# A change to a kernel

A Trainium2 kernel in raw Bass. Each change is traced through the code before it is run; then its result is given, and at the end why.

## The inputs

From the reference program:

~~~python
D_MODEL = 1024
BATCH = 1
SEQ = 256
DEPTH = 2
N_HEADS_A = 8
HEAD_DIM_A = 64
KV_LATENT = 256
IDX_HEADS = 8
IDX_DIM = 64
TOPK_MAX = 256
Q_BLOCK = 128
SSM_D_INNER = 1024
SSM_HEADS = 16
SSM_HEAD_DIM = SSM_D_INNER // SSM_HEADS
SSM_GROUPS = 2
SSM_STATE = 128
SSM_CONV = 4
SSM_CHUNK = 128
SC_WIDTH = D_MODEL
SC_CONV = 3
D_FF = -(-8 * D_MODEL // (3 * 256)) * 256
EPS = 1e-6
A_SIZES = (N_HEADS_A * HEAD_DIM_A, KV_LATENT, IDX_HEADS * IDX_DIM, IDX_DIM, IDX_HEADS)
B_SIZES = (SSM_D_INNER, SSM_D_INNER + 2 * SSM_GROUPS * SSM_STATE, SSM_HEADS)
D_IN_EVEN = sum(A_SIZES) + sum(B_SIZES)
D_OUT_EVEN = N_HEADS_A * HEAD_DIM_A + SSM_D_INNER
DEPTH_2 = 1
NORM_EPS = 1e-6
HG_HEADS = 4
HG_KDIM = 128
HG_VDIM = 128
HG_CHUNK = 64
HG_WIDTH = HG_HEADS * HG_KDIM
ATT_GROUPS = ((128, 1), (512, 4), (2048, 16))
ATT_N_GROUPS = 3
ATT_HEADS_PER_GROUP = 4
ATT_HEAD_DIM = 64
ATT_BLOCK = 128
ATT_WIDTH = ATT_N_GROUPS * ATT_HEADS_PER_GROUP * ATT_HEAD_DIM
PEER_HEADS = 8
def setup_inputs(seed=0):
    out = dict(first_inputs(seed))
    for name, value in second_inputs(seed + 1).items():
        if name != "x":
            out[name + "_2"] = value
    return out
def setup_inputs(seed=0):
    import zlib
    import numpy as np
    out = dict(_drawn_inputs(seed))
    spreads = {}
    factors = {'l0_kv_norm': 4.246,
     'l1_ffn_norm': 2.712,
     'norm1_g_2': 2.761,
     'hg_norm_g_2': 13.186,
     'hg_lb_logits_2': 43.493,
     'q_norm_g_2': 6.319,
     'k_norm_g_2': 25.147,
     'norm2_g_2': 24.288}
    for name, (base, spread) in spreads.items():
        noise = np.random.default_rng([zlib.crc32(name.encode()), seed]).standard_normal(out[name].shape)
        drawn = base * np.exp(spread * noise) if base else spread * noise
        out[name] = __import__('jax').numpy.asarray(drawn.astype(out[name].dtype))
    for name, factor in factors.items():
        out[name] = (out[name] * factor).astype(out[name].dtype)
    return out
~~~

## The kernel

This version passes the check below. Parts that the changes do not touch are left out, as marked.

~~~python
from contextlib import ExitStack
import concourse.bass as bass
import numpy as np
from concourse import mybir
ALU = mybir.AluOpType
ACT = mybir.ActivationFunctionType
AX = mybir.AxisListType
F32 = mybir.dt.float32
F32R = mybir.dt.float32r
U32 = mybir.dt.uint32
P = 128
S = 256
NT = S // P
# ... lines 14 to 31 left out
PEER_H, PEER_K, NKEYS = 8, 16, 128
GATED = 48
EARLY = NKEYS - GATED
BUILD_ITERS = 4
BUILD_UNITS = GATED // BUILD_ITERS
BUILD_GROUPS = S // (4 * BUILD_ITERS)
# ... lines 38 to 49 left out
NVEC = _n
ROW = {}
_n = 0
for _name, _w in (("kv_norm", KV), ("A_log", SSM_H), ("dt_bias", SSM_H), ("D", SSM_H)):
    ROW[_name] = (_n, _n + _w)
    _n += _w
NROW = _n
LATE_SCALE = (0, 1, 2, 3, 5, 6)
SUMS_BEFORE = {1: 0, 2: 1, 3: 2, 5: 3, 6: 5}
SCALED_SUMS = (1, 2, 3)
NTH = {0: 0, 1: 1, 2: 2, 3: 3, 6: 4}
class Phase:
    def __init__(self, name, iters, units, first):
        assert iters == 1 or units % SLOTS == 0
        self.name, self.iters, self.units, self.first = name, iters, units, first
def pipeline_phases(name, n, m, up):
    iters = (n - 1) // m
    left = n - iters * m
    return [(f"{name}_head", 1, up), (f"{name}_loop", iters, m * (up + 1)),
            (f"{name}_tail", 1, (left - 1) * (up + 1) + 1)]
def stream_phases():
    out = [("l0_index", 1, 8),
           ("l0_feature", 1, 16),
           ("l0_z", 1, KC),
           ("l0_out", 1, 12)]
    out += pipeline_phases("ffn0", FC, 4, 2)
    out += pipeline_phases("sc", KC, 2, 3)
    out += pipeline_phases("ffn1", FC, 4, 2)
    out += [("l2_token", 1, KC + 2),
            ("l2_mix", 1, 24),
# ... lines 80 to 86 stand in the diff
        phases[name] = Phase(name, iters, units, first)
        first += iters * units
    return phases, first
PHASES, NUNITS = stream_phases()
def loop_turns(n, m, q):
    return len(range(q, n, m))
def bank_turns():
    out = []
    def norm(n):
        out.extend((f"hT{n}_{j}", (4, 6, 5, 7)[j], 1) for j in range(4))
    def attention(name, n, logit_banks, at, pt, o):
        for i in range(n + 2):
            if i < n:
                for b in range(logit_banks[i]):
                    out.append((f"{name}_s{i}_{b}", at[i % len(at)] + b, 1))
            if 1 <= i <= n:
                for b in range(logit_banks[i - 1]):
                    out.append((f"{name}_pT{i - 1}_{b}", pt + b, 1))
            if i >= 2:
                out.append((f"{name}_o{i - 2}", o[i % len(o)], 1))
    norm(0)
    out += [("rb0", 7, 1), ("idx0", 0, 1), ("idx1", 1, 1), ("idx2", 2, 1), ("ckv0", 3, 1), ("ckv1", 4, 1)]
    out += [("small", 5, 1), ("q0", 6, 1), ("q1", 7, 1)]
    out += [("il0", 0, 1), ("il1", 1, 1), ("il2", 2, 1), ("il3", 5, 1)]
    out += [("cT", 3, 1), ("KT0", 4, 1), ("KT1", 3, 1), ("il4", 0, 1), ("il5", 1, 1), ("V0", 4, 1), ("V1", 3, 1)]
    for i in range(NT * H_A):
        out += [(f"dsa_s{i}", 0, 1), (f"dsa_pT{i}", 4, 1)]
    out += [("dsa_o0", 5, 1), ("dsa_o1", 5, 1)]
    out += [("x0", 6, 6), ("x1", 7, 6)]
    out += [("acs", 1, 1), ("BT", 2, 1), ("cb", 3, 1), ("ab0", 3, 1), ("xsT0", 1, 1), ("xsT2", 2, 1)]
# ... lines 117 to 147 left out
    out += [(f"early{q}", 4 + q, EARLY // 4) for q in range(4)]
    out += [("sel0", 0, 1), ("sel1", 1, 1), ("iota", 1, 1)]
    out += [(f"G{q}", (0, 2, 3, 7)[q], S // 16) for q in range(4)]
    out += [(f"build{q}", 4 + q, GATED // 3) for q in range(3)]
    out += [(f"acc6_{k}", k, 1) for k in range(4)]
    return out
ANNOUNCED_ELSEWHERE = ("idx", "ckv", "q0", "q1", "x0", "x1", "z_", "acc", "ffn0_", "sc_", "ffn1_", "tok", "mix",
                       "gates", "pq", "early", "build", "iota")
def count_turns():
    used, full, at = [0] * 8, [0] * 8, {}
    for name, bank, iters in bank_turns():
        at[name] = (bank, used[bank], full[bank])
        used[bank] += iters
        if not name.startswith(ANNOUNCED_ELSEWHERE):
            full[bank] += iters
    return at
TURNS = count_turns()
def build(nc, stream, x, vec, row, row2, kv_w, br_w, key_w, spill, out):
# ... lines 166 to 170 left out
    with ctx:
# ... lines 172 to 195 left out
        mx8 = sb("mx8", [P, 8])
        A_hi, A_lo = sb("A_hi", [P, 2, S], F32R), sb("A_lo", [P, 2, S], F32R)
# ... lines 198 to 203 left out
        selT = sb("selT", [P, 3, S])
# ... lines 205 to 281 left out
        SEL = c.take(NT * 3 * P, "p (n w c) -> p n w c", n=NT, w=3)
        iota16 = c.take(16)
        assert c.at <= GATED * S
        G = arena[:, 0:NKEYS * S].rearrange("p (i t) -> p i t", t=S)
# ... lines 286 to 304 left out
        def ev(name):
            if name not in events:
                events[name] = sem(name)
            return events[name]
        def number(phase, e, i=0, k=1, more=0):
            p = PHASES[phase]
            return k * (p.first + e) + more if isinstance(i, int) and i == 0 else \
                i * (k * p.units) + (k * (p.first + e) + more)
        def slot(phase, e):
            return (PHASES[phase].first + e) % SLOTS
        def turn_of(phase, e, i=0, more=0):
            p = PHASES[phase]
            return (p.first + e) // SLOTS + more if isinstance(i, int) and i == 0 else \
                i * (p.units // SLOTS) + ((p.first + e) // SLOTS + more)
        def unit_in(phase, e, i=0):
# ... lines 320 to 324 left out
        def unit_used(phase, e, i=0):
            return halves_used, number(phase, e, i, 2, 2)
        def half_slot(phase, e, k):
            return (2 * (PHASES[phase].first + e) + k) % HSLOTS
        def before_turn(name, i=0):
            bank, n, _ = TURNS[name]
            return bank_free[bank], i + n
        def fills(name):
            return bank_full[TURNS[name][0]], 1
        def full(name, i=0):
            bank, _, n = TURNS[name]
            return bank_full[bank], i + (n + 1)
        def frees(name):
            return bank_free[TURNS[name][0]], 1
        def read_out(name, i=0):
            bank, n, _ = TURNS[name]
            return bank_free[bank], i + (n + 1)
        def bank(name):
            return psum[TURNS[name][0]]
        def chunk(j):
            return G[:, j, :] if isinstance(j, int) else G[:, bass.ds(j, 1), :].rearrange("p i t -> p (i t)")
# ... lines 346 to 349 left out
        class Chain:
# ... lines 351 to 358 left out
            def leave(self, iters):
                assert self.n - self.start == self.per, (self.n - self.start, self.per)
                self.n += self.per * (iters - 1)
                self.i = 0
        def over_chunks(eng, name, chunks, m, up, body, chain=None, per=0, second=None):
            iters = (chunks - 1) // m
            body(f"{name}_head", 0, 0, 0, 0, 0)
            with eng.Fori(0, iters) as i:
# ... lines 367 to 372 left out
                if chain:
                    chain.leave(iters)
            for n, j in enumerate(range(iters * m + 1, chunks)):
# ... lines 376 to 378 left out
            if second:
                second(f"{name}_tail", PHASES[f"{name}_tail"].units - 1, 0)
# ... lines 381 to 391 left out
        def _(sp):
# ... lines 393 to 401 left out
            for p in PHASES.values():
                if p.iters == 1:
# ... lines 404 to 410 left out
                elif p.name == "peer_build":
                    for n in range(GATED):
                        i, e = n // BUILD_UNITS, n % BUILD_UNITS
# ... lines 414 to 418 left out
                    for n in range(GATED - SPILL_LAG, GATED):
                        spill_late.append(n)
                elif p.name == "peer_rest":
                    for b in range(STAGED):
                        sp.wait_ge(ev(f"spilled{b}"), 16 * (GATED // STAGED))
                    sp.wait_ge(*full("G3", S // 16 - 1))
                    for n in range(GATED):
# ... lines 426 to 432 left out
                        elif n > SLOTS and n - SLOTS + BACK - 1 < GATED:
                            sp.wait_ge(ev("reweighed"), n - SLOTS)
                            back_one(n - SLOTS + BACK - 1)
                elif p.name == "peer_late":
                    for n in range(EARLY):
# ... lines 438 to 443 left out
                else:
                    with sp.Fori(0, p.iters) as i:
# ... lines 446 to 457 left out
        def _(pool):
# ... lines 459 to 476 left out
            nc.gpsimd.iota(iota128[:], [[1, P]], 0, 0,
# ... lines 478 to 485 left out
            for p in PHASES.values():
                if p.name in ("peer_late", "peer_rest"):
                    continue
                if p.iters == 1:
                    for e in range(p.units):
                        split_unit(p.name, e)
                else:
                    with pool.Fori(0, p.iters) as i:
# ... lines 494 to 504 left out
        def _(pe):
            mm = nc.tensor.matmul
            def transposes(name, blocks):
                pe.wait_ge(*before_turn(name))
                for q, v in enumerate(blocks):
                    last = nc.tensor.transpose(bank(name)[:, q * P:(q + 1) * P], v, ident[:])
                last.then_inc(*fills(name))
# ... lines 512 to 523 left out
            def passes(dst, w, x, start, stop, swap=False):
                for n, (a, b) in enumerate(((w[0], x[0]), (w[1], x[0]), (w[0], x[1]))):
# ... lines 526 to 532 left out
            def feature(dst, phase, e, i=0, after=None, between=None):
                for half in range(2):
                    pe.wait_ge(*half_split(phase, e, i, half))
                    for c in range(4):
                        k = 4 * half + c
                        if after is not None and k % 2 == 0:
                            pe.wait_ge(*read_out(f"hT{after}_{k // 2}"))
# ... lines 540 to 558 left out
            def rows_product(n, phase, e, lhs, first, final, i=0, after=None, opens=False):
                for h in range(2):
                    pe.wait_ge(*half_split(phase, e, i, h))
                    if after is not None:
                        pe.wait_ge(*read_out(after))
# ... lines 564 to 573 left out
            def attention_step(name, i, n, logits, values):
                if i < n:
                    for bk, parts in enumerate(logits(i)):
# ... lines 577 to 595 left out
            def mixer0():
# ... lines 597 to 608 left out
                def index_logits(j):
# ... lines 610 to 612 left out
                    for n, h in enumerate(heads):
# ... lines 614 to 769 left out
                def output(k):
                    lhs = (A_hi[:, k, :], A_lo[:, k, :]) if k < 2 else chunk_of_h(k % 8)
                    after = f"oT{k // 2}" if k < 4 else f"yT{(k - 4) // 2}"
                    rows_product("acc0", "l0_out", k, lhs, k == 0, k == 11, 0, after, k == 0)
# ... lines 774 to 805 left out
            def gated(n, name, chunks, m, nup, up, down):
                iters = (chunks - 1) // m
                up(f"{name}_head", 0, 0, 0, 0)
                spread_scale(n)
                with pe.Fori(0, iters) as i:
# ... lines 811 to 815 left out
                for j in range(iters * m, chunks):
# ... lines 817 to 821 left out
            def ffn(n, name):
# ... lines 823 to 827 left out
                def down(phase, e, q, turn, i, final=False):
                    pe.wait_ge(ev(f"{name}_act"), turn * 4 + (q + 1))
                    rows_product(f"acc{n}", phase, e, (A_hi[:, q % 2, :], A_lo[:, q % 2, :]), False, final, i)
                gated(n, name, FC, 4, 2, up, down)
            def short_conv():
# ... lines 833 to 839 left out
                def down(phase, e, q, turn, i, final=False):
                    pe.wait_ge(ev("sc_act"), turn * 2 + (q + 1))
                    rows_product("acc2", phase, e, (A_hi[:, q % 2, :], A_lo[:, q % 2, :]), False, final, i)
# ... lines 843 to 993 left out
                                      YBT[:, k, :], start=(k == 0), stop=(k == 1))
                    last.then_inc(*fills(f"brb{j}"))
                    if j == 0:
                        for k in range(4):
                            pe.wait_ge(*before_turn(f"acc5_{k}"))
                    if j >= 2:
                        out_rows(j - 2)
                out_rows(2)
                out_rows(3)
            def experts():
                for i in range(2):
                    for q in range(2):
                        pe.wait_ge(*before_turn(f"pq{q}", i))
                        for e in range(2):
                            feature(bank(f"pq{q}")[:, e * S:(e + 1) * S], "peer_q", 2 * q + e, i,
                                    6 if i == q == e == 0 else None)
                spread_scale(6)
                for q in range(2):
                    pe.wait_ge(*read_out(f"pq{q}", 1))
                pe.wait_ge(ev("keys_loaded"), 16)
                for j in range(8):
                    t, h0, half = j // 4, 4 * (j % 4 // 2), slice(64 * (j % 2), 64 * (j % 2) + 64)
                    pe.wait_ge(*before_turn(f"ps{j}"))
                    for n in range(4):
                        h = h0 + n
                        last = mm(bank(f"ps{j}")[:, n * P:(n + 1) * P], QP[half, h, t * P:(t + 1) * P],
                                  keys[half, h * P:(h + 1) * P], start=True, stop=True)
                    last.then_inc(*fills(f"ps{j}"))
                for phase, at in (("peer_early0", 0), ("peer_early1", PHASES["peer_early0"].iters)):
                    with pe.Fori(0, PHASES[phase].iters) as i:
# ... lines 1024 to 1033 stand in the diff
                    pe.wait_ge(ev("one_hot"), i * BUILD_GROUPS + (g + 1))
                    for n in range(4):
                        last = mm(bank(name)[:, n * P:(n + 1) * P], OH1[:, g % 2, n, :], OH2[:, g % 2, n, :],
                                  start=True, stop=True)
                    last.then_inc(*fills(name))
# ... lines 1039 to 1046 stand in the diff
                for phase, at in (("peer_late", 0), ("peer_rest", EARLY)):
                    with pe.Fori(0, PHASES[phase].iters) as i:
                        for q in range(4):
                            pe.wait_ge(ev("late_act"), i * 4 + (at + q + 1))
                            rows_product("acc6", phase, q, (A_hi[:, q % 2, :], A_lo[:, q % 2, :]), False, False, i)
            norm(0)
            mixer0()
            norm(1)
            ffn(1, "ffn0")
            norm(2)
            short_conv()
            norm(3)
            ffn(3, "ffn1")
            norm(5)
            mixer2()
            norm(6)
            experts()
        @block.scalar
        def _(act):
            A = nc.scalar.activation
            chain = Chain(act, scalar_chain)
            def round_unit(phase, e, i=0, halves=range(2)):
                act.wait_ge(*unit_in(phase, e, i))
                for k in halves:
                    if not isinstance(i, int) or 2 * (PHASES[phase].first + e) + k >= HSLOTS:
                        act.wait_ge(halves_used, number(phase, e, i, 2, k + 1 - HSLOTS))
                    A(w_hi[:, half_slot(phase, e, k), :], ring[:, slot(phase, e), k * HALF:(k + 1) * HALF],
                      ACT.Copy).then_inc(rounded, 1)
            def follow(phase, e, i=0, halves=range(2)):
                at = PHASES[phase].first + e + AHEAD + (i * PHASES[phase].units if isinstance(i, int) else 0)
                if at < NUNITS:
                    round_unit(phase, e + AHEAD, i, halves)
# ... lines 1079 to 1081 left out
            def high(n, gain, parts=range(4)):
                for j in parts:
                    act.wait_ge(*full(f"hT{n}_{j}"))
                    A(h_hi[:, 2 * j, :], bank(f"hT{n}_{j}")[:, 0:S], ACT.Copy, scale=vcol(gain, 2 * j))
                    A(h_hi[:, 2 * j + 1, :], bank(f"hT{n}_{j}")[:, S:2 * S], ACT.Copy,
# ... lines 1087 to 1106 left out
            def attention_step(name, i, lg, pt, widths):
# ... lines 1108 to 1112 left out
                if 1 <= i <= n:
                    w = widths[i - 1]
                    for bk in range((w + 511) // 512):
                        act.wait_ge(*full(f"{name}_pT{i - 1}_{bk}"))
                        w1 = min(512, w - 512 * bk)
                        A(pt[:, (i - 1) % 2, 512 * bk:512 * bk + w1], bank(f"{name}_pT{i - 1}_{bk}")[:, 0:w1],
                          ACT.Copy).then_inc(*frees(f"{name}_pT{i - 1}_{bk}"))
            def mixer0():
# ... lines 1121 to 1123 left out
                def index_queries(j):
                    act.wait_ge(*unit_used("l0_index", 2 * j + 1))
                    A(F0[:, 2 * j - 1:2 * j + 1, :], bank(f"idx{j}")[:].rearrange("p (c t) -> p c t", t=S),
                      ACT.Copy).then_inc(*frees(f"idx{j}"))
                def queries(j):
                    act.wait_ge(*unit_used("l0_feature", 2 * j + 1))
                    A(F0[:, 5 + 2 * j:7 + 2 * j, :], bank(f"q{j}")[:].rearrange("p (c t) -> p c t", t=S),
                      ACT.Copy).then_inc(*frees(f"q{j}"))
# ... lines 1132 to 1162 left out
                A(CT.rearrange("p c t -> p (c t)"), bank("cT")[:], ACT.Copy).then_inc(*frees("cT"))
                A(dts[:, 224:256], dts[:, 192:224], ACT.Ln, bias=ones[:, 0:1]).then_inc(ev("dt_log"), 1)
                for m in range(2):
                    act.wait_ge(*full(f"KT{m}"))
                    A(KT[:, 2 * m:2 * m + 2, :], bank(f"KT{m}")[:].rearrange("p (c t) -> p c t", t=S),
                      ACT.Copy).then_inc(*frees(f"KT{m}"))
                relu(4)
                relu(5)
                for t in range(NT):
                    act.wait_ge(*full(f"V{t}"))
                    A(V0[:, t, :], bank(f"V{t}")[:], ACT.Copy).then_inc(*frees(f"V{t}"))
                def attend(i):
                    if i >= 1 and i <= NT * H_A:
                        w = P * ((i - 1) // H_A + 1)
                        act.wait_ge(*full(f"dsa_pT{i - 1}"))
                        A(PT0[:, (i - 1) % 2, 0:w], bank(f"dsa_pT{i - 1}")[:, 0:w],
                          ACT.Copy).then_inc(*frees(f"dsa_pT{i - 1}"))
# ... lines 1180 to 1192 left out
                for u in range(12):
# ... lines 1194 to 1208 left out
                    if u == 6:
                        act.wait_ge(*full("BT"))
                        A(BT, bank("BT")[:, 0:2 * P], ACT.Copy).then_inc(*frees("BT"))
                decay(1)
                conv_silu(2)
                for k in range(KC):
# ... lines 1215 to 1221 left out
                    if k == 4:
                        act.wait_ge(*full("st0"))
                        A(PREV[:, 0, :], bank("st0")[:], ACT.Copy).then_inc(*frees("st0"))
                        decay(3)
                    if k == 5:
                        act.wait_ge(*full("st1"))
                        A(PREV[:, 1, :], bank("st1")[:], ACT.Copy).then_inc(*frees("st1"))
                        act.wait_ge(*full("oT0"))
                        A(A_hi[:], bank("oT0")[:].rearrange("p (c t) -> p c t", t=S), ACT.Copy).then_inc(ev("oT_high"), 1)
# ... lines 1231 to 1251 left out
                def turned(j):
                    act.wait_ge(*full(f"yT{j}"))
                    for c in range(2):
                        ins = A(h_hi[:, (4 + 2 * j + c) % 8, :], bank(f"yT{j}")[:, c * S:(c + 1) * S], ACT.Copy,
# ... lines 1256 to 1260 left out
                A(h_hi[:, 2:4, :], bank("oT1")[:].rearrange("p (c t) -> p c t", t=S), ACT.Copy).then_inc(ev("oT_high"), 1)
# ... lines 1262 to 1286 left out
            def short_conv():
                def body(phase, e, q, turn, i, j):
# ... lines 1289 to 1293 left out
                    A(SCG[:, q, 1, :], bank(f"sc_gate{q}")[:, 0:S], ACT.Copy).then_inc(*frees(f"sc_gate{q}"))
                    follow(phase, e + 2, i)
                over_chunks(act, "sc", KC, 2, 3, body, second=follow)
            def mixer2():
# ... lines 1298 to 1300 left out
                for k in range(4):
                    act.wait_ge(*unit_used("l2_token", KC - 1))
                    A(VT[:, k // 2, (k % 2) * 512:(k % 2 + 1) * 512], bank(f"tok_{k}")[:],
                      ACT.Copy, scale=stat[:, 6 + k // 2:7 + k // 2]).then_inc(*frees(f"tok_{k}"))
# ... lines 1305 to 1307 left out
                for t in range(NT):
                    A(VT[:, t, 1024:1280], bank(f"tok{4 + t}")[:, 0:256], ACT.Copy,
# ... lines 1310 to 1313 left out
                for p in range(12):
# ... lines 1315 to 1329 left out
                    elif p < 10:
                        A(to, v, ACT.Copy)
# ... lines 1332 to 1353 left out
                    if p == 8:
                        for j in range(2):
                            act.wait_ge(*full(f"ksT{j}"))
                            A(KST[:, 4 * j:4 * j + 4, :], bank(f"ksT{j}")[:].rearrange("p (n f) -> p n f", f=P),
                              ACT.Copy).then_inc(*frees(f"ksT{j}"))
# ... lines 1359 to 1361 left out
                for p in range(8):
                    follow("l2_gates", 2 * p)
                    follow("l2_gates", 2 * p + 1)
                    if p < 2:
                        act.wait_ge(*full(f"ho{p}"))
                        A(HT[:, p * 512:(p + 1) * 512], bank(f"ho{p}")[:], ACT.Square)
                        A(HG[:, p * 512:(p + 1) * 512], bank(f"ho{p}")[:], ACT.Copy).then_inc(*frees(f"ho{p}"))
                    if p == 4:
                        act.wait_ge(ev("hss_ms"), 2)
                        A(HT, HT, ACT.Sqrt).then_inc(ev("hss_rms"), 1)
                    attention_step("dil", p, LG1, PT1, DIL_WIDTHS)
                attention_step("dil", NT * 4, LG1, PT1, DIL_WIDTHS)
                act.wait_ge(*full("ybT"))
                A(YBT.rearrange("p c t -> p (c t)"), bank("ybT")[:], ACT.Copy).then_inc(*frees("ybT"))
                for p in range(2):
                    act.wait_ge(*read_out(f"gates{p}", 3))
                for j in range(4):
                    A(F2[:, 24 + 2 * j:26 + 2 * j, :], F2[:, 24 + 2 * j:26 + 2 * j, :], ACT.Sigmoid)
                    A(F2[:, 32 + 2 * j:34 + 2 * j, :], F2[:, 32 + 2 * j:34 + 2 * j, :],
                      ACT.Sigmoid).then_inc(ev("gate_sig"), 1)
                for e in range(8):
                    follow("l2_out", e)
            def experts():
                for i in range(2):
                    for q in range(2):
                        follow("peer_q", 2 * q, i)
                        if i == q == 0:
                            root(6)
                        act.wait_ge(*unit_used("peer_q", 2 * q + 1, i))
                        A(QP[:, bass.ds(i * 4 + 2 * q, 2), :], bank(f"pq{q}")[:].rearrange("p (c t) -> p c t", t=S),
                          ACT.Copy).then_inc(*frees(f"pq{q}"))
                        follow("peer_q", 2 * q + 1, i)
                for j in range(8):
                    act.wait_ge(*full(f"ps{j}"))
# ... lines 1396 to 1431 stand in the diff
                    A(A_hi[:, (q + 1) % 2, :], chunk(i * 4 + (GATED + q + 1)), ACT.Copy).then_inc(ev("late_high"), 1)
                    follow("peer_late", q, i)
                def rest_step(q, i):
                    act.wait_ge(*unit_used("peer_rest", q - 1, i))
                    act.wait_ge(ev("reweighed"), i * 4 + (q + 2))
                    A(A_hi[:, (q + 1) % 2, :], chunk(i * 4 + (q + 1)), ACT.Copy).then_inc(ev("late_high"), 1)
                    follow("peer_rest", q, i)
                with act.Fori(0, late - 1) as i:
                    for q in range(4):
                        late_step(q, i)
                for q in range(3):
                    late_step(q, late - 1)
                act.wait_ge(*unit_used("peer_late", 2, late - 1))
                act.wait_ge(ev("reweighed"), 1)
                A(A_hi[:, 0, :], chunk(0), ACT.Copy).then_inc(ev("late_high"), 1)
                follow("peer_late", 3, late - 1)
                with act.Fori(0, rest - 1) as i:
                    for q in range(4):
                        rest_step(q, i)
                for q in range(3):
                    rest_step(q, rest - 1)
            act.dma_start(vecs[:], vec).then_inc(ev("vecs_loaded"), 16)
            act.wait_ge(ev("ident_made"), 1)
            chain(A(att[:, 0:1], ones[:, 0:1], ACT.Sqrt))
            act.wait_ge(ev("vecs_loaded"), 16)
            high(0, "attn_norm", (0,))
            round_unit("l0_index", 0, 0, (0,))
            high(0, "attn_norm", (1,))
            round_unit("l0_index", 0, 0, (1,))
            high(0, "attn_norm", (2, 3))
# ... lines 1462 to 1476 left out
        def _(dve):
# ... lines 1478 to 1511 left out
            def norm_late(n, gain, nth):
# ... lines 1513 to 1528 left out
                V.memset(mx8[:], 0.0).then_inc(*frees(f"rb{n}"))
# ... lines 1530 to 1541 left out
            def attention_step(name, i, lg, widths, parts, output):
                n = len(widths)
                if i < n:
                    if i >= 2:
                        dve.wait_ge(*full(f"{name}_pT{i - 2}_{(widths[i - 2] + 511) // 512 - 1}"))
                    for bk, segments in enumerate(parts(i)):
# ... lines 1548 to 1563 left out
            def mixer0():
# ... lines 1565 to 1589 left out
                def scores(t):
                    w = (t + 1) * P
                    for j, (t1, heads, name) in enumerate(INDEX_BANKS):
# ... lines 1593 to 1595 left out
                        for n, h in enumerate(heads):
# ... lines 1597 to 1608 left out
                def choose(t, times):
                    w = (t + 1) * P
                    for _ in range(times):
                        chain(V.max(mx8[:], SC[:, t, 0:w]))
                        chain(V.match_replace(SC[:, t, 0:w], mx8[:], SC[:, t, 0:w], MARK))
# ... lines 1614 to 1696 left out
                def gate(n):
# ... lines 1698 to 1702 left out
                    else:
                        dve.wait_ge(ev("z_gate"), t + 1)
                        V.tensor_tensor(y_of(n), y_of(n), bank(f"z_{n}")[:], ALU.mult).then_inc(ev("y_gated"), 1)
                        V.memset(mx8[:, 4 * t:4 * t + 4], 0.0).then_inc(*frees(f"z_{n}"))
# ... lines 1707 to 1717 left out
                def low_attended(j):
                    high, low = ((A_hi[:], A_lo[:]), (h_hi[:, 2:4, :], h_lo[:, 2:4, :]))[j]
# ... lines 1720 to 1799 left out
            def split_product(q, event):
                chain(V.tensor_copy(A_hi[:, q % 2, :], PR[:, q % 2, :]))
                V.tensor_tensor(A_lo[:, q % 2, :], PR[:, q % 2, :], A_hi[:, q % 2, :].bitcast(F32),
                                ALU.subtract).then_inc(ev(event), 1)
            def ffn(n, name):
# ... lines 1805 to 1814 left out
                add_to_residual(n, f"{name}_tail", PHASES[f"{name}_tail"].units - 1)
            def short_conv():
# ... lines 1817 to 1833 left out
                add_to_residual(2, "sc_tail", PHASES["sc_tail"].units - 1)
            def mixer2():
# ... lines 1836 to 1854 left out
                V.memset(mx8[:], 0.0).then_inc(*frees("rb5"))
# ... lines 1856 to 1948 left out
                                        ALU.mult, ALU.add).then_inc(*frees(f"hss{i - 2}"))
                        dve.wait_ge(*read_out(f"hss{i - 2}"))
                        dve.sem_inc(ev("hss_ms"), 1)
                    if i == 5:
                        dve.wait_ge(ev("hss_rms"), 1)
                        chain(V.reciprocal(HT, HT))
                        chain(V.tensor_tensor(HG, HG, HT, ALU.mult))
                        dve.wait_ge(ev("mix_silu"), 2)
                        V.scalar_tensor_tensor(h4(YA), h4(HG), vcol("hg_norm"), F2[:, 20:24, :], ALU.mult,
                                               ALU.mult).then_inc(ev("ya_ready"), 1)
                mg = MG.rearrange("p (c t) -> p c t", t=S)
                for j in range(4):
                    c2 = slice(2 * j, 2 * j + 2)
                    b2 = lambda n: bank(n)[:].rearrange("p (c t) -> p c t", t=S)
                    dve.wait_ge(ev("gate_sig"), j + 1)
                    dve.wait_ge(*full(f"bra{j}"))
                    V.tensor_tensor(mg[:, c2, :], b2(f"bra{j}"), F2[:, 24 + 2 * j:26 + 2 * j, :],
                                    ALU.mult).then_inc(*frees(f"bra{j}"))
                    dve.wait_ge(*full(f"brb{j}"))
                    V.tensor_tensor(F2[:, 32 + 2 * j:34 + 2 * j, :], b2(f"brb{j}"), F2[:, 32 + 2 * j:34 + 2 * j, :],
                                    ALU.mult).then_inc(*frees(f"brb{j}"))
                    dve.wait_ge(*read_out(f"bra{j}"))
                    dve.wait_ge(*read_out(f"brb{j}"))
                    chain(V.tensor_tensor(mg[:, c2, :], mg[:, c2, :], F2[:, 32 + 2 * j:34 + 2 * j, :], ALU.add))
                    chain(V.tensor_copy(h_hi[:, c2, :], mg[:, c2, :]))
                    V.tensor_tensor(h_lo[:, c2, :], mg[:, c2, :], h_hi[:, c2, :].bitcast(F32),
                                    ALU.subtract).then_inc(ev("merged"), 1)
                add_to_residual(5, "l2_out", 7)
            def experts():
                chain(V.tensor_copy(iota16, iota128[:, 0:16]))
# ... lines 1979 to 1985 stand in the diff
                        emitted.append(u)
                for t in range(NT):
                    for h in range(PEER_H):
                        for k in range(2):
                            dve.wait_ge(*read_out(f"ps{4 * t + 2 * (h // 4) + k}"))
                            s, v = PS[:, t, h, k, :], T16[:, t, h, k, :]
                            at = ((t * PEER_H + h) * 2 + k) * 16
                            idx = I16[:, at:at + 16].bitcast(U32)
                            chain(V.max(v[:, 0:8], s))
                            chain(V.max_index(idx[:, 0:8], v[:, 0:8], s))
                            chain(V.match_replace(PW, v[:, 0:8], s, MARK))
                            chain(V.max(v[:, 8:16], PW))
                            chain(V.max_index(idx[:, 8:16], v[:, 8:16], PW))
                            scaled_early(1)
                        chain(V.tensor_tensor(CAND.rearrange("p (i j) -> p i j", i=16),
                                              T16[:, t, h, 0, :].unsqueeze(2).broadcast_to([P, 16, 16]),
                                              T16[:, t, h, 1, :].unsqueeze(1).broadcast_to([P, 16, 16]), ALU.add))
                        v, idx = TS[:, t, h, :], PU[:, t, h * 16:(h + 1) * 16].bitcast(U32)
                        chain(V.max(v[:, 0:8], CAND))
                        chain(V.max_index(idx[:, 0:8], v[:, 0:8], CAND))
                        scaled_early(1)
# ... lines 2007 to 2013 stand in the diff
                                    ALU.subtract).then_inc(ev("top_diff"), 1)
                    half = slice(t * 256, (t + 1) * 256)
                    chain(V.tensor_copy(IF[:, t, :, :, :].rearrange("p h k c -> p (h k c)"),
                                        I16[:, half].bitcast(U32)))
                    chain(V.tensor_scalar(PU2[:, 0, :].bitcast(U32), PU[:, t, :].bitcast(U32), 4, None,
                                          ALU.logical_shift_right))
                    chain(V.tensor_scalar(PU2[:, 1, :].bitcast(U32), PU[:, t, :].bitcast(U32), 15, None,
                                          ALU.bitwise_and))
                    chain(V.tensor_copy(PF.rearrange("p k f -> p (k f)"),
                                        PU2.rearrange("p k f -> p (k f)").bitcast(U32)))
# ... lines 2024 to 2034 stand in the diff
                    chain(V.reciprocal(PF[:, 1, 0:PEER_H], PF[:, 0, 0:PEER_H]))
                    V.tensor_tensor(SEL[:, t, 2, :].rearrange("p (h c) -> p h c", h=PEER_H), TS[:, t, :, :],
# ... lines 2037 to 2043 stand in the diff
                chain(V.tensor_copy(iota, iota128[:]))
                def one_hots(n):
                    if n >= 2:
                        dve.wait_ge(*full(f"G{(n - 2) % 4}", (n - 2) // 4))
                    for k in range(4):
                        tok = 4 * n + k
                        V.tensor_scalar(OH1[:, n % 2, k, :], iota, selT[:, 0, tok:tok + 1],
                                        selT[:, 2, tok:tok + 1], ALU.is_equal, ALU.mult)
                    second = selT[:, 1, 4 * n:4 * n + 4]
                    V.tensor_tensor(OH2[:, n % 2, :, :], iota.unsqueeze(1).broadcast_to([P, 4, P]),
                                    second.unsqueeze(2).broadcast_to([P, 4, P]),
                                    ALU.is_equal).then_inc(ev("one_hot"), 1)
                def weigh(n):
                    name = f"G{n % 4}"
                    dve.wait_ge(*full(name, n // 4))
                    dve.wait_ge(ev("gates_copied"), n + 1)
                    a4 = G[:, GATED:NKEYS, 4 * n:4 * n + 4].rearrange("p k t -> p t k")
                    V.tensor_tensor(a4, a4, bank(name)[:].rearrange("p (t k) -> p t k", t=4)[:, :, GATED:NKEYS],
# ... lines 2062 to 2083 stand in the diff
                    for k in range(2):
                        hs = half_slot(phase, e, k)
                        dve.wait_ge(*half_rounded(phase, e, i, k))
                        V.tensor_tensor(w_lo[:, hs, :], ring[:, slot(phase, e), k * HALF:(k + 1) * HALF],
                                        w_hi[:, hs, :].bitcast(F32), ALU.subtract) \
                            .then_inc(split[slot(phase, e)] if k else first_split, 1)
                def low(q, j, c):
                    dve.wait_ge(ev("late_high"), c + 1)
                    V.tensor_tensor(A_lo[:, q % 2, :], chunk(j), A_hi[:, q % 2, :].bitcast(F32),
                                    ALU.subtract).then_inc(ev("late_act"), 1)
                def reweigh(c):
                    b = back[:, c % BACK, :]
                    dve.wait_ge(ev(f"back{c % BACK}_in"), 16 * (c // BACK + 1))
                    V.tensor_tensor(G[:, c, :], G[:, c, :], b, ALU.mult).then_inc(ev("reweighed"), 1)
# ... lines 2098 to 2107 stand in the diff
                        low(q + 1, i * 4 + (GATED + q + 1), i * 4 + (q + 1))
                        split_unit("peer_late", q + 2, i)
                for q in range(4):
                    n = EARLY - 4 + q
                    if q < 3:
                        low(q + 1, GATED + n + 1, n + 1)
                    else:
                        low(0, 0, EARLY)
                    if q < 2:
                        reweigh(q)
                        split_unit("peer_late", q + 2, late - 1)
                    else:
                        split_unit("peer_rest", q - 2)
                for n in range(GATED):
                    if n + 1 < GATED:
                        low(n + 1, n + 1, EARLY + n + 1)
                    if n + 2 < GATED:
                        reweigh(n + 2)
                        split_unit("peer_rest", (n + 2) % 4, (n + 2) // 4)
                add_to_residual(6, "peer_rest", 3, rest - 1)
            dve.wait_ge(ev("vecs_loaded"), 16)
            final = vecs[:, VEC["final_norm"][0]:VEC["final_norm"][1]]
            chain(V.tensor_tensor(final, final, vecs[:, VEC["norm1"][0]:VEC["norm1"][1]], ALU.mult))
            norm_late(0, "attn_norm", 1)
            mixer0()
            norm_late(1, "ffn0_norm", 2)
            ffn(1, "ffn0")
            norm_late(2, "conv_norm", 3)
            short_conv()
            norm_late(3, "ffn1_norm", 4)
            ffn(3, "ffn1")
# ... lines 2139 to 2159 left out
def _layout(a):
# ... lines 2161 to 2177 left out
    stream = np.concatenate([
# ... lines 2179 to 2187 left out
        pu[GATED:], pu[:GATED], pv[GATED:], pv[:GATED]])
# ... lines 2189 to 2201 left out
def kernel(**inputs):
# ... lines 2203 to 2208 left out
    spill = nc.dram_tensor("spill", (GATED, P, S), F32, kind="Internal").ap()
# ... lines 2210 to 2213 left out
~~~

## The check

Each version is built for the chip and then run in the instruction-level simulator with its race detector on. The run must end, and the outputs must be finite and agree with the reference within bounds. A version can fail by a data race, a semaphore race, a deadlock, NaN or inf, wrong values, a read of memory that it has not written, or a refusal by the build. The simulator fills memory that was never written with NaN and refuses most reads of bytes that still belong to an earlier tile.

## Change 1, to the kernel above

~~~diff
--- before.py
+++ after.py
@@ -80,7 +80,7 @@
             ("l2_gates", 1, 16),
             ("l2_out", 1, 8),
             ("peer_q", 2, 4)]
-    out += [("peer_early0", EARLY // 4 - 4, 4), ("peer_early1", 4, 4), ("peer_build", BUILD_ITERS, BUILD_UNITS),
+    out += [("peer_early0", EARLY // 4 - 2, 4), ("peer_early1", 2, 4), ("peer_build", BUILD_ITERS, BUILD_UNITS),
             ("peer_late", EARLY // 4, 4), ("peer_rest", GATED // 4, 4)]
     phases, first = {}, 0
     for name, iters, units in out:
@@ -1024,10 +1024,11 @@
                         for q in range(4):
                             pe.wait_ge(*before_turn(f"early{q}", i + at))
                             feature(bank(f"early{q}")[:, 0:S], phase, q, i)
-                for t in range(NT):
-                    pe.wait_ge(ev("chosen"), t + 1)
-                    pe.wait_ge(*before_turn(f"sel{t}"))
-                    transposes(f"sel{t}", [SEL[:, t, w, :] for w in range(3)])
+                    if at == 0:
+                        for t in range(NT):
+                            pe.wait_ge(ev("chosen"), t + 1)
+                            pe.wait_ge(*before_turn(f"sel{t}"))
+                            transposes(f"sel{t}", [SEL[:, t, w, :] for w in range(3)])
                 def scatter(g, i):
                     name, turn = f"G{g % 4}", i * (BUILD_GROUPS // 4) + g // 4
                     pe.wait_ge(*before_turn(name, turn))
@@ -1039,8 +1040,8 @@
                 with pe.Fori(0, BUILD_ITERS) as i:
                     for g in range(BUILD_GROUPS):
                         scatter(g, i)
-                        if g % 4 < 3:
-                            e = 3 * (g // 4) + g % 4
+                        if g % 4:
+                            e = 3 * (g // 4) + g % 4 - 1
                             pe.wait_ge(*before_turn(f"build{e % 3}", i * (BUILD_UNITS // 3) + e // 3))
                             feature(bank(f"build{e % 3}")[:, 0:S], "peer_build", e, i)
                 open_sums(6)
@@ -1396,36 +1397,43 @@
                     h0 = 4 * (j % 4 // 2)
                     A(PS[:, j // 4, h0:h0 + 4, j % 2, :], bank(f"ps{j}")[:].rearrange("p (h c) -> p h c", c=NKEYS),
                       ACT.Copy).then_inc(*frees(f"ps{j}"))
-                for phase, at in (("peer_early0", GATED), ("peer_early1", GATED + 4 * PHASES["peer_early0"].iters)):
-                    with act.Fori(0, PHASES[phase].iters) as i:
-                        for q in range(4):
-                            follow(phase, q, i)
-                            act.wait_ge(*read_out(f"early{q}", i + (at - GATED) // 4))
-                            A(chunk(i * 4 + (at + q)), chunk(i * 4 + (at + q)), ACT.Gelu)
-                    if phase == "peer_early0":
-                        for t in range(NT):
+                def activated(u):
+                    act.wait_ge(*read_out(f"early{u % 4}", u // 4))
+                    A(chunk(GATED + u), chunk(GATED + u), ACT.Gelu)
+                before_last = 4 * PHASES["peer_early0"].iters
+                for u in range(EARLY):
+                    phase, at = ("peer_early0", u) if u < before_last else ("peer_early1", u - before_last)
+                    follow(phase, at % 4, at // 4)
+                    if u >= 1:
+                        activated(u - 1)
+                    for t, after in enumerate((32, 58)):
+                        if u == after:
                             act.wait_ge(ev("top_diff"), t + 1)
                             A(TS[:, t, :, :], TS[:, t, :, :], ACT.Exp,
                               scale=stat[:, 6 + t:7 + t]).then_inc(ev("top_exp"), 1)
-                for t in range(NT):
-                    act.wait_ge(*full(f"sel{t}"))
-                    A(selT[:, :, t * P:(t + 1) * P], bank(f"sel{t}")[:, 0:3 * P].rearrange("p (w t) -> p w t", w=3),
-                      ACT.Copy).then_inc(*frees(f"sel{t}"))
+                    if u == before_last:
+                        for t in range(NT):
+                            act.wait_ge(*full(f"sel{t}"))
+                            A(selT[:, :, t * P:(t + 1) * P],
+                              bank(f"sel{t}")[:, 0:3 * P].rearrange("p (w t) -> p w t", w=3),
+                              ACT.Copy).then_inc(*frees(f"sel{t}"))
+                activated(EARLY - 1)
                 for n in range(BUILD_ITERS * BUILD_GROUPS):
                     i, g = n // BUILD_GROUPS, n % BUILD_GROUPS
                     act.wait_ge(*full(f"G{n % 4}", n // 4))
                     A(G[:, 0:GATED, 4 * n:4 * n + 4].rearrange("p k t -> p t k"),
                       bank(f"G{n % 4}")[:].rearrange("p (t k) -> p t k", t=4)[:, :, 0:GATED],
                       ACT.Copy).then_inc(ev("gates_copied"), 1)
-                    if g % 4 < 3:
-                        e = 3 * (g // 4) + g % 4
+                    if g % 4:
+                        e = 3 * (g // 4) + g % 4 - 1
                         c = i * BUILD_UNITS + e
                         follow("peer_build", e, i)
+                        if c == GATED - 1:
+                            for q in range(4):
+                                act.wait_ge(*read_out(f"G{q}", S // 16 - 1))
+                            A(A_hi[:, 0, :], G[:, GATED, :], ACT.Copy).then_inc(ev("late_high"), 1)
                         act.wait_ge(*read_out(f"build{c % 3}", c // 3))
                         A(stage[:, c % STAGED, :], stage[:, c % STAGED, :], ACT.Gelu).then_inc(ev("staged"), 1)
-                for q in range(4):
-                    act.wait_ge(*read_out(f"G{q}", S // 16 - 1))
-                A(A_hi[:, 0, :], G[:, GATED, :], ACT.Copy).then_inc(ev("late_high"), 1)
                 late, rest = PHASES["peer_late"].iters, PHASES["peer_rest"].iters
                 def late_step(q, i):
                     act.wait_ge(*unit_used("peer_late", q - 1, i))
@@ -1979,7 +1987,7 @@
                 emitted = []
                 def scaled_early(n):
                     for u in range(len(emitted), min(len(emitted) + n, EARLY)):
-                        phase, at = ("peer_early0", 0) if u < EARLY - 16 else ("peer_early1", EARLY - 16)
+                        phase, at = ("peer_early0", 0) if u < EARLY - 8 else ("peer_early1", EARLY - 8)
                         dve.wait_ge(*unit_used(phase, u % 4, (u - at) // 4))
                         V.tensor_tensor(chunk(GATED + u), RB6[:], bank(f"early{u % 4}")[:, 0:S],
                                         ALU.mult).then_inc(*frees(f"early{u % 4}"))
@@ -2007,7 +2015,6 @@
                         chain(V.match_replace(CW, v[:, 0:8], CAND, MARK))
                         chain(V.max(v[:, 8:16], CW))
                         chain(V.max_index(idx[:, 8:16], v[:, 8:16], CW))
-                        scaled_early(1)
                     chain(V.tensor_copy(SEL[:, t, 2, 0:PEER_H], TS[:, t, :, 0]))
                     V.tensor_tensor(TS[:, t, :, :], TS[:, t, :, :],
                                     SEL[:, t, 2, 0:PEER_H].unsqueeze(2).broadcast_to([P, PEER_H, 16]),
@@ -2024,11 +2031,13 @@
                     for k in range(2):
                         chain(V.tensor_tensor(EQ, PF[:, k, :].unsqueeze(2).broadcast_to([P, 128, 16]),
                                               iota16.unsqueeze(1).broadcast_to([P, 128, 16]), ALU.is_equal))
+                        scaled_early(1)
                         e4 = EQ.rearrange("p (h c) a -> p h c a", h=PEER_H)
                         chain(V.tensor_tensor(e4, e4, IF[:, t, :, k, :].unsqueeze(2).broadcast_to([P, PEER_H, 16, 16]),
                                               ALU.mult))
                         scaled_early(1)
                         chain(V.tensor_reduce(SEL[:, t, k, :], EQ, AX.X, ALU.add))
+                        scaled_early(1)
                 for t in range(NT):
                     dve.wait_ge(ev("top_exp"), t + 1)
                     chain(V.tensor_reduce(PF[:, 0, 0:PEER_H], TS[:, t, :, :], AX.X, ALU.add))
@@ -2037,7 +2046,7 @@
                                     PF[:, 1, 0:PEER_H].unsqueeze(2).broadcast_to([P, PEER_H, 16]),
                                     ALU.mult).then_inc(ev("chosen"), 1)
                     dve.wait_ge(ev("chosen"), t + 1)
-                scaled_early(EARLY)
+                scaled_early(EARLY - 8 - len(emitted))
                 for t in range(NT):
                     dve.wait_ge(*read_out(f"sel{t}"))
                 iota = bank("iota")[:, 0:P]
@@ -2062,22 +2071,25 @@
                                     ALU.mult).then_inc(*frees(name))
                 def scaled_hid(n):
                     i, g = n // BUILD_GROUPS, n % BUILD_GROUPS
-                    if g % 4 < 3:
-                        e = 3 * (g // 4) + g % 4
+                    if g % 4:
+                        e = 3 * (g // 4) + g % 4 - 1
                         c = i * BUILD_UNITS + e
                         dve.wait_ge(*unit_used("peer_build", e, i))
                         if c >= STAGED:
                             dve.wait_ge(ev(f"spilled{c % STAGED}"), 16 * (c // STAGED))
                         V.tensor_tensor(stage[:, c % STAGED, :], RB6[:], bank(f"build{c % 3}")[:, 0:S],
                                         ALU.mult).then_inc(*frees(f"build{c % 3}"))
-                for n in range(S // 4):
+                one_hots(0)
+                one_hots(1)
+                scaled_early(8)
+                for n in range(2, S // 4):
                     one_hots(n)
-                    if n >= 2:
-                        weigh(n - 2)
-                        scaled_hid(n - 2)
-                for n in range(S // 4 - 2, S // 4):
-                    weigh(n)
-                    scaled_hid(n)
+                    weigh(n - 2)
+                    scaled_hid(n - 2)
+                V.memset(mx8[:], 0.0).then_inc(*frees("iota"))
+                weigh(S // 4 - 2)
+                scaled_hid(S // 4 - 2)
+                weigh(S // 4 - 1)
                 for q in range(4):
                     dve.wait_ge(*read_out(f"G{q}", S // 16 - 1))
                 def split_unit(phase, e, i=0):
@@ -2098,10 +2110,10 @@
                 last = PHASES["peer_build"].iters - 1
                 for k in range(2):
                     dve.wait_ge(*half_split("peer_build", BUILD_UNITS - 1, last, k))
-                V.memset(mx8[:], 0.0).then_inc(*frees("iota"))
                 late, rest = PHASES["peer_late"].iters, PHASES["peer_rest"].iters
                 split_unit("peer_late", 0)
                 low(0, GATED, 0)
+                scaled_hid(S // 4 - 1)
                 split_unit("peer_late", 1)
                 with dve.Fori(0, late - 1) as i:
                     for q in range(4):
~~~

### Trace

1. The hunks, in order.
 - Phases: `peer_early0` goes from 16 to 18 trips and `peer_early1` from 4 to 2. The total stays at 80 units.
 - PE, selection: the `sel0`/`sel1` transposes (banks 0, 1) move between the two early loops.
 - PE, build: feature e moves from g%4 in 0..2 to g%4 in 1..3 (banks 4 to 6).
 - ACT, early: the Fori becomes a Python loop with Gelu one unit late, `top_exp` at u=32 and u=58, and sel copies at u=72.
 - ACT, build: the same g shift, and the first `late_high` moves inside c==47, before the last Gelu.
 - DVE, early: the split constant becomes EARLY-8 and the `scaled_early` calls move. The last 8 come after `one_hots(0)` and `one_hots(1)`.
 - DVE, build: the g shift, `frees("iota")` earlier, and `scaled_hid(63)` after `low(0, GATED, 0)`.

2. Phase numbers. 18·4 + 2·4 = 80, so `peer_build.first` is unchanged. `EARLY - 8` = 72 = 4·18 agrees with `before_last`. For u=72, `unit_used("peer_early1", 0, 0)` is the 73rd early unit. For u=79 it is q=3, i=1, the 80th. Static i≥1 takes the second branch of `number`, i·units plus the first, which gives the same unit. These agree.

3. DVE emission counts. Each head prints three `scaled_early(1)`: two in the k loop and one after the first CAND `max_index`. Eight heads give 24. The selection block adds 2·3 = 6. At `top_diff` 1 the count is 24; after t=0 it is 30; at `top_diff` 2 it is 54; before the first `top_exp` wait it is 60. Then `scaled_early(EARLY - 8 - len(emitted))` is 12, units 60 to 71, and 8 remain for later.

4. Does ACT reach the exps before DVE stops for them? At u=32 ACT has done `activated(31)`, which needs the 32nd emission. DVE supplies it early in t=1 without any `top_exp` wait. At u=58 ACT has done `activated(57)`, the 58th emission, and 60 come before DVE blocks. The margin is two units. `follow` at u=58 needs PE progress. With 60 frees PE can run through unit 63, because `before_turn` asks only for the free four units back. AHEAD and HSLOTS stand in omitted lines, but the rounding distance behind `follow(u)` is the one the earlier loop had. This wait is met.

5. Can the sel transposes stall everything? PE runs units 0 to 71 and then waits on `chosen`. Unit 71 needs the free of unit 67. `chosen` comes after 60 emissions plus `top_exp`, neither of which needs a unit beyond 59. DVE then emits 60 to 71 while PE finishes them. ACT at u=72 does `follow`, then `activated(71)`, then `full("sel0")`. PE transposes with no need for unit 72, and next it can run 72 to 75, since frees for 68 to 71 exist. DVE waits `read_out(sel)`, which ACT supplies, then copies iota into bank 1. No cycle.

6. One-hots before the last eight products. `one_hots(0)` and `(1)` carry no wait and need `selT`, covered by `read_out(sel t)`. PE takes unit 76 only after DVE frees unit 72, inside `scaled_early(8)`, which waits `unit_used` for 72 first; that is available. `OH1`/`OH2` are allocated in omitted lines. They cannot be over early operands such as `h_hi` or `RB6`, because the build phase interleaves features and `RB6` products with one-hot writes. Their earlier write thus meets no live operand among those printed.

7. Is the early Exp safe against DVE? Exp of `TS[:, 0]` may now run during t=1. DVE t=1 writes `TS[:, 1]`, and `TS[:, 0]` is next read after `top_exp` 1. The `SEL[:, 0, 2, 0:8]` copy is chained before `top_diff`. Closed.

8. Last early Gelus against weigh. `activated(79)` waits the 20th turn of early3, then writes chunk 127. `weigh(0)` reads chunks 48 to 127 after `gates_copied` 1, posted by a later ACT instruction. The Trainium skill's PSUM page states that the ScalarE queue is strict FIFO, and the earlier Gelus were published through the same kind of later ACT increment. The `G3` bank 7 turn counts 20 early3 frees, all issued before the scatters can use it.

9. Build pipeline, first trips. n=0: PE scatter 0. n=1: scatter 1 and unit 0. n=2: scatter 2 needs `one_hot` 3, from `one_hots(2)` after `full` G0. n=3: needs `one_hots(3)`, after `weigh(0)`. n=4: needs `one_hots(4)`, after `weigh(1)` and `scaled_hid(1)`, the latter on unit 0, already issued. n=5: unit 3 needs `build0` freed by `scaled_hid(1)`. ACT at n=1 copies gates before waiting on `build0`, so `weigh(1)` is not starved. Middle, n=33: i=2, g=1, e=0, c=24 on all three engines. Last, n=63: g=15, e=3·3+3-1=11, c=47. n=59 gives c=44, whose free unit 47 needs.

10. The tail as a possible deadlock. At c==47 ACT has posted `gates_copied` 64 and followed. It then waits for all G banks, which DVE supplies by `weigh(62)` and `weigh(63)` before touching build unit 47. ACT posts `late_high` 1 and then waits `build2`. DVE waits the pool's split of unit 47, splits late unit 0 (rounded no later than `follow` at c=47), does `low(0, GATED, 0)` on `late_high` 1, then `scaled_hid(63)`. PE issues unit 47 independently of those. ACT then does the last Gelu, `staged` 48. No wait is circular. `spilled` for c=47 refers to an older stage slot; the spill lines are omitted, but the `staged` order by c is unchanged, so its increment precedes as before.

11. Early release of bank 1. `frees("iota")` follows `one_hots(63)`, `weigh(61)` and `scaled_hid(61)` on the in-order DVE. No later DVE line reads `iota`. Its count is still sel1's free plus one, which `acc6_1` expects. PE sums use banks 0 to 3 and `scaled_hid(63)` reads bank 6, so a concurrent late product does not share its bank. Does `A_hi[:, 0]` have an older reader? PE's last A operands precede experts, and PE does not use it until `late_act` 1.

12. Weighing. The narrowest places are the two-unit margin before `top_exp` 2 and the swapped tail around `late_high` 1. The former is closed by 58 ≤ 60 emissions, the latter by `weigh(63)` preceding both waits. The riskiest new access is the earlier OH write, closed by step 6 as far as the printed lines go. The forecast is a pass, with residual doubt in the omitted allocation and spill lines.

Verdict before the run: it passes the check (chance of passing: 84 in 100).

### Result

The version passed the check. It also gave the right result on a Trainium2 chip.

## Why change 1 passed

A near version deadlocked:

~~~text
DeadlockException: Deadlock detected!
simulate(): machine quiescent with 10 timeline(s) still parked — deadlock:
  Core 0: DVE waits for ACT, ACT waits for DVE.
  The program has branches, so an instruction said to be still to come may never run.
  Core 0: DVE is stuck at I-13052 (TensorReduce, kernel.py:2043): top_exp (Sem220) is 1 and must be >= 2. ACT I-10167 (Activation, kernel.py:1412) would add 1, but comes 14 instructions after I-10144, where ACT is stuck.
[cut]
~~~

From that version to this one:

~~~diff
--- before.py
+++ after.py
@@ -1407,5 +1407,5 @@
                     if u >= 1:
                         activated(u - 1)
-                    for t, after in enumerate((before_last // 2, before_last - 8)):
+                    for t, after in enumerate((32, 58)):
                         if u == after:
                             act.wait_ge(ev("top_diff"), t + 1)
~~~

The tightest place is the loop between ACT and DVE around `top_exp`. DVE emits three early products per head, so 24 per token tile, and six per tile in the selection block: 24, 30, 54, then 60. It then blocks at `dve.wait_ge(ev("top_exp"), t + 1)`. Units 60 and up are freed only after both of these waits: 60 to 71 by `scaled_early(EARLY - 8 - len(emitted))`, and 72 to 79 by the later `scaled_early(8)`.

ACT reaches the second Exp at u=58 after `activated(57)`, which needs 58 products. Since 58 is at most 60, `for t, after in enumerate((32, 58))` keeps the wait reachable. `top_diff` 2 is posted after 54.

The near version used `(before_last // 2, before_last - 8)`, which is 36 and 64 with `before_last` = 72. The first Exp was reachable, so `top_exp` became 1. The second stood behind `activated(63)`, needing 64 products where 60 existed. ACT likely parked at the `read_out` of unit 60, taken at u=61. The message does not name that wait, but it puts the missing increment 14 instructions after I-10144, where ACT is stuck, while DVE stands at `top_exp` 1, needing 2. The rule comes from the code's emission count; the message confirms the cycle.

The trace in hindsight. The forecast was right. Steps 3 and 4 decided it: 60 products before the first `top_exp` wait against 58 needed, a margin of two. The recount gives the same values, 24, 30, 54, 60 and then 12 and 8 more. The tail counts also agree: n=59 gives c=44 and n=63 gives c=47. Step 6 rests on left-out allocation lines and an inference from the interleaved build phase. Steps 4 and 10 rest on the hidden rounding distance in `follow`, and step 10 on the hidden spill lines as well. The simulator pass settles those doubts for the checker; the correct result on the chip is reported separately.

To carry over. When an engine's wait is placed at a unit number inside a loop that consumes another engine's products, count the products that engine issues before it blocks on the reply, and check that the consumer needs no more than that many before it replies.
